# Waits that order the tensor and vector engines over shared PSUM banks in the second block's query/key preparation

A Trainium2 kernel in raw Bass, reviewed for correctness before it was run.

## The reference

~~~python
import math
import jax, jax.numpy as jnp
from jax import lax
import numpy as np
D_MODEL = 1024
BATCH = 1
SEQ = 512
DEPTH = 1
D_MIX = 2 * D_MODEL
D_CONV = D_MIX // 2
D_LRU = D_MIX - D_CONV
CONV_GROUPS = 8
LRU_HEADS = 8
LRU_HEAD_DIM = D_LRU // LRU_HEADS
CONV_KERNEL = 31
SHORT_CONV = 4
LRU_C = 8.0
D_IN = 3 * D_CONV + 2 * D_LRU
EPS = 1e-6
def rmsnorm(x, g):
    xf = x.astype(jnp.float32)
    y = xf * lax.rsqrt(jnp.mean(xf * xf, axis=-1, keepdims=True) + EPS)
    return (y * g.astype(jnp.float32)).astype(x.dtype)
def layernorm(x, g, b):
    xf = x.astype(jnp.float32)
    mu = jnp.mean(xf, axis=-1, keepdims=True)
    var = jnp.mean(jnp.square(xf - mu), axis=-1, keepdims=True)
    y = (xf - mu) * lax.rsqrt(var + EPS)
    return (y * g.astype(jnp.float32) + b.astype(jnp.float32)).astype(x.dtype)
def causal_depthwise_conv(v, w, b):
    k, ch = w.shape
    y = lax.conv_general_dilated(
        v, w.astype(v.dtype)[:, None, :], window_strides=(1,),
        padding=[(k - 1, 0)], dimension_numbers=("NWC", "WIO", "NWC"),
        feature_group_count=ch)
    return y + b.astype(v.dtype)
def linear_scan(a, bx):
    def step(h, inp):
        a_t, b_t = inp
        h = a_t * h + b_t
        return h, h
    h0 = jnp.zeros((a.shape[0], a.shape[2]), jnp.float32)
    _, hs = lax.scan(step, h0, (jnp.swapaxes(a, 0, 1), jnp.swapaxes(bx, 0, 1)))
    return jnp.swapaxes(hs, 0, 1)
def first_inputs(seed: int = 0) -> dict:
    key = jax.random.key(seed)
    ks = jax.random.split(key, 24)
    f32 = jnp.float32
    nrm = lambda k, s, sc: (jax.random.normal(k, s, f32) * sc)
    x = jax.random.normal(ks[0], (BATCH, SEQ, D_MODEL), f32)
    c = jax.random.normal(ks[1], (BATCH, D_MODEL), f32)
    norm_g = 1.0 + nrm(ks[2], (DEPTH, D_MODEL), 0.05)
    mod_w = nrm(ks[3], (DEPTH, D_MODEL, 3 * D_MODEL), 0.5 * D_MODEL ** -0.5)
    mod_b = nrm(ks[4], (DEPTH, 3 * D_MODEL), 0.02)
    w_in = nrm(ks[5], (DEPTH, D_MODEL, D_IN), D_MODEL ** -0.5)
    dw_w = nrm(ks[6], (DEPTH, CONV_KERNEL, D_CONV), CONV_KERNEL ** -0.5)
    dw_b = nrm(ks[7], (DEPTH, D_CONV), 0.02)
    cln_g = 1.0 + nrm(ks[8], (DEPTH, D_CONV), 0.05)
    cln_b = nrm(ks[9], (DEPTH, D_CONV), 0.02)
    pw2_w = nrm(ks[10], (DEPTH, D_CONV, D_CONV), D_CONV ** -0.5)
    pw2_b = nrm(ks[11], (DEPTH, D_CONV), 0.02)
    sc_w = nrm(ks[12], (DEPTH, SHORT_CONV, D_LRU), SHORT_CONV ** -0.5)
    sc_b = nrm(ks[13], (DEPTH, D_LRU), 0.02)
    wr = nrm(ks[14], (DEPTH, LRU_HEADS, LRU_HEAD_DIM, LRU_HEAD_DIM), LRU_HEAD_DIM ** -0.5)
    br = nrm(ks[15], (DEPTH, D_LRU), 0.02)
    wi = nrm(ks[16], (DEPTH, LRU_HEADS, LRU_HEAD_DIM, LRU_HEAD_DIM), LRU_HEAD_DIM ** -0.5)
    bi = nrm(ks[17], (DEPTH, D_LRU), 0.02)
    a0 = jax.random.uniform(ks[18], (DEPTH, D_LRU), f32, 0.9, 0.999)
    s = a0 ** (1.0 / LRU_C)
    lam = jnp.log(s) - jnp.log1p(-s)
    w_out = nrm(ks[19], (DEPTH, D_MIX, D_MODEL), D_MIX ** -0.5)
    final_g = 1.0 + nrm(ks[20], (D_MODEL,), 0.05)
    return {"x": x, "c": c, "norm_g": norm_g, "mod_w": mod_w, "mod_b": mod_b,
            "w_in": w_in, "dw_w": dw_w, "dw_b": dw_b, "cln_g": cln_g, "cln_b": cln_b,
            "pw2_w": pw2_w, "pw2_b": pw2_b, "sc_w": sc_w, "sc_b": sc_b,
            "wr": wr, "br": br, "wi": wi, "bi": bi, "lam": lam,
            "w_out": w_out, "final_g": final_g}
def first_block(x, c, norm_g, mod_w, mod_b, w_in, dw_w, dw_b, cln_g, cln_b,
              pw2_w, pw2_b, sc_w, sc_b, wr, br, wi, bi, lam, w_out, final_g):
    bsz, seq, _ = x.shape
    c_act = jax.nn.silu(c)
    for l in range(DEPTH):
        mod = c_act @ mod_w[l] + mod_b[l]
        shift, scale, gate = jnp.split(mod, 3, axis=-1)
        h = rmsnorm(x, norm_g[l]) * (1.0 + scale[:, None, :]) + shift[:, None, :]
        u = h @ w_in[l]
        cv, cg, cs, lx, ls = jnp.split(
            u, [D_CONV, 2 * D_CONV, 3 * D_CONV, 3 * D_CONV + D_LRU], axis=-1)
        v = cv * jax.nn.sigmoid(cg)
        v = causal_depthwise_conv(v, dw_w[l], dw_b[l])
        v = jax.nn.silu(layernorm(v, cln_g[l], cln_b[l]))
        v = v @ pw2_w[l] + pw2_b[l]
        y_conv = v * jax.nn.silu(cs)
        xs = causal_depthwise_conv(lx, sc_w[l], sc_b[l])
        xh = xs.reshape(bsz, seq, LRU_HEADS, LRU_HEAD_DIM)
        r = jax.nn.sigmoid(jnp.einsum("bshd,hde->bshe", xh, wr[l]).reshape(bsz, seq, D_LRU) + br[l])
        i = jax.nn.sigmoid(jnp.einsum("bshd,hde->bshe", xh, wi[l]).reshape(bsz, seq, D_LRU) + bi[l])
        log_a = (-LRU_C * r.astype(jnp.float32)
                 * jax.nn.softplus(-lam[l].astype(jnp.float32)))
        a = jnp.exp(log_a)
        mult = jnp.sqrt(-jnp.expm1(2.0 * log_a))
        bx = mult * (i * xs).astype(jnp.float32)
        hs = linear_scan(a, bx).astype(x.dtype)
        y_lru = hs * jax.nn.silu(ls)
        y = jnp.concatenate([y_conv, y_lru], axis=-1) @ w_out[l]
        x = x + (1.0 + gate[:, None, :]) * y
    return rmsnorm(x, final_g)
N_META = 16
GRID_W = 64
Q_BLOCK = 128
ROPE_THETA = 10000.0
MLA_HEADS = 4
Q_LORA = 256
KV_LORA = 128
NOPE_DIM = 128
ROPE_DIM = 64
V_DIM = 128
QK_DIM = NOPE_DIM + ROPE_DIM
GQA_HEADS = 4
GQA_KV_HEADS = 2
GQA_DIM = 128
AXIAL_HALF = GQA_DIM // 2
MLA_WIDTH = MLA_HEADS * V_DIM
GQA_WIDTH = GQA_HEADS * GQA_DIM
MIX_WIDTH = MLA_WIDTH + GQA_WIDTH
IN_SPLITS = (Q_LORA, KV_LORA, ROPE_DIM, GQA_HEADS * GQA_DIM, GQA_KV_HEADS * GQA_DIM, GQA_KV_HEADS * GQA_DIM)
IN_COLS = sum(IN_SPLITS)
IN_OFFSETS = tuple(int(o) for o in np.cumsum(IN_SPLITS)[:-1])
N_EXPERTS = 32
TOP_K = 4
D_FF = D_MODEL
SWIGLU_LIMIT = 7.0
SWIGLU_ALPHA = 1.702
RMS_EPS = 1e-6
LN_EPS = 1e-5
DEEPNORM_ALPHA = (2.0 * DEPTH) ** 0.25
DEEPNORM_BETA = (8.0 * DEPTH) ** -0.25
def _rmsnorm(x, g):
    xf = x.astype(jnp.float32)
    y = xf * lax.rsqrt(jnp.mean(xf * xf, axis=-1, keepdims=True) + RMS_EPS)
    return (y * g.astype(jnp.float32)).astype(x.dtype)
def _layernorm(x, g, b):
    xf = x.astype(jnp.float32)
    mu = jnp.mean(xf, axis=-1, keepdims=True)
    var = jnp.mean(jnp.square(xf - mu), axis=-1, keepdims=True)
    y = (xf - mu) * lax.rsqrt(var + LN_EPS)
    return (y * g.astype(jnp.float32) + b.astype(jnp.float32)).astype(x.dtype)
def _rope_cos_sin(pos, dim):
    inv = ROPE_THETA ** (-jnp.arange(0, dim, 2, dtype=jnp.float32) / dim)
    ang = pos.astype(jnp.float32)[:, None] * inv[None, :]
    return jnp.cos(ang)[:, None, :], jnp.sin(ang)[:, None, :]
def _rotate(x, cos, sin):
    xf = x.astype(jnp.float32)
    x1, x2 = jnp.split(xf, 2, axis=-1)
    return jnp.concatenate([x1 * cos - x2 * sin, x1 * sin + x2 * cos], axis=-1).astype(x.dtype)
def _attend(q, k, v, scale):
    s = jnp.einsum('bqkgd,bskd->bkgqs', q, k).astype(jnp.float32) * scale
    p = jax.nn.softmax(s, axis=-1).astype(v.dtype)
    return jnp.einsum('bkgqs,bskd->bqkgd', p, v)
def _blocked_attention(q, k, v, scale):
    B, L, H, Dq = q.shape
    Hk = k.shape[2]
    G = H // Hk
    Dv = v.shape[-1]
    q = q.reshape(B, L, Hk, G, Dq)
    o_meta = _attend(q[:, :N_META], k, v, scale)
    n_blk = (L - N_META) // Q_BLOCK
    qb = q[:, N_META:].reshape(B, n_blk, Q_BLOCK, Hk, G, Dq).transpose(1, 0, 2, 3, 4, 5)
    ob = lax.map(lambda qi: _attend(qi, k, v, scale), qb)
    ob = ob.transpose(1, 0, 2, 3, 4, 5).reshape(B, L - N_META, Hk, G, Dv)
    return jnp.concatenate([o_meta, ob], axis=1).reshape(B, L, H, Dv)
def _mixer(h, pos_1d, row, col, w_in, g_q_a, w_q_b, g_kv_a, w_kv_b, g_q_gqa, g_k_gqa, g_o_mla, g_o_gqa, w_o):
    B, L, _ = h.shape
    z = jnp.einsum('bld,dc->blc', h, w_in)
    q_a, kv_a, k_pe, q_g, k_g, v_g = jnp.split(z, IN_OFFSETS, axis=-1)
    cos1, sin1 = _rope_cos_sin(pos_1d, ROPE_DIM)
    q = jnp.einsum('blr,rc->blc', _rmsnorm(q_a, g_q_a), w_q_b).reshape(B, L, MLA_HEADS, QK_DIM)
    q_m = jnp.concatenate([q[..., :NOPE_DIM], _rotate(q[..., NOPE_DIM:], cos1, sin1)], axis=-1)
    kv = jnp.einsum('blr,rc->blc', _rmsnorm(kv_a, g_kv_a), w_kv_b).reshape(B, L, MLA_HEADS, NOPE_DIM + V_DIM)
    k_rot = _rotate(k_pe[:, :, None, :], cos1, sin1)
    k_m = jnp.concatenate([kv[..., :NOPE_DIM], jnp.broadcast_to(k_rot, (B, L, MLA_HEADS, ROPE_DIM))], axis=-1)
    v_m = kv[..., NOPE_DIM:]
    o_mla = _blocked_attention(q_m, k_m, v_m, QK_DIM ** -0.5).reshape(B, L, MLA_WIDTH)
    cos_r, sin_r = _rope_cos_sin(row, AXIAL_HALF)
    cos_c, sin_c = _rope_cos_sin(col, AXIAL_HALF)
    def axial(t):
        return jnp.concatenate([_rotate(t[..., :AXIAL_HALF], cos_r, sin_r),
                                _rotate(t[..., AXIAL_HALF:], cos_c, sin_c)], axis=-1)
    qg = axial(_rmsnorm(q_g.reshape(B, L, GQA_HEADS, GQA_DIM), g_q_gqa))
    kg = axial(_rmsnorm(k_g.reshape(B, L, GQA_KV_HEADS, GQA_DIM), g_k_gqa))
    vg = v_g.reshape(B, L, GQA_KV_HEADS, GQA_DIM)
    o_gqa = _blocked_attention(qg, kg, vg, GQA_DIM ** -0.5).reshape(B, L, GQA_WIDTH)
    o = jnp.concatenate([_rmsnorm(o_mla, g_o_mla), _rmsnorm(o_gqa, g_o_gqa)], axis=-1)
    return jnp.einsum('blc,cd->bld', o, w_o)
def _clamped_swiglu(hgu):
    x_glu = jnp.minimum(hgu[..., ::2], SWIGLU_LIMIT)
    x_lin = jnp.clip(hgu[..., 1::2], -SWIGLU_LIMIT, SWIGLU_LIMIT)
    return x_glu * jax.nn.sigmoid(SWIGLU_ALPHA * x_glu) * (x_lin + 1.0)
def _moe_sequence(h, w_router, b_router, w_gate_up, b_gate_up, w_down, b_down):
    L = h.shape[0]
    logits = (jnp.einsum('ld,de->le', h, w_router) + b_router).astype(jnp.float32)
    top_val, top_idx = lax.top_k(logits, TOP_K)
    gates = jax.nn.softmax(top_val, axis=-1).astype(h.dtype)
    flat_e = top_idx.reshape(-1)
    order = jnp.argsort(flat_e)
    tok = order // TOP_K
    e_sorted = flat_e[order]
    group_sizes = jnp.bincount(flat_e, length=N_EXPERTS).astype(jnp.int32)
    xs = h[tok]
    hgu = lax.ragged_dot(xs, w_gate_up, group_sizes) + b_gate_up[e_sorted]
    act = _clamped_swiglu(hgu)
    out = lax.ragged_dot(act, w_down, group_sizes) + b_down[e_sorted]
    out = out * gates.reshape(-1)[order][:, None]
    return jax.ops.segment_sum(out, tok, num_segments=L)
def second_inputs(seed: int = 0) -> dict:
    key = jax.random.key(seed)
    ks = jax.random.split(key, 28)
    f32 = jnp.float32
    def nrm(k, shape, scale):
        return jax.random.normal(k, shape, f32) * scale
    def gain(k, shape):
        return 1.0 + 0.05 * jax.random.normal(k, shape, f32)
    Dp = DEPTH
    return {
        'x': jax.random.normal(ks[0], (BATCH, SEQ, D_MODEL), f32),
        'meta_tokens': nrm(ks[1], (N_META, D_MODEL), 1.0),
        'ln_emb_g': gain(ks[2], (D_MODEL,)),
        'ln_emb_b': nrm(ks[3], (D_MODEL,), 0.02),
        'w_in': nrm(ks[4], (Dp, D_MODEL, IN_COLS), D_MODEL ** -0.5),
        'g_q_a': gain(ks[5], (Dp, Q_LORA)),
        'w_q_b': nrm(ks[6], (Dp, Q_LORA, MLA_HEADS * QK_DIM), Q_LORA ** -0.5),
        'g_kv_a': gain(ks[7], (Dp, KV_LORA)),
        'w_kv_b': nrm(ks[8], (Dp, KV_LORA, MLA_HEADS * (NOPE_DIM + V_DIM)), KV_LORA ** -0.5),
        'g_q_gqa': gain(ks[9], (Dp, GQA_DIM)),
        'g_k_gqa': gain(ks[10], (Dp, GQA_DIM)),
        'g_o_mla': gain(ks[11], (Dp, MLA_WIDTH)),
        'g_o_gqa': gain(ks[12], (Dp, GQA_WIDTH)),
        'w_o': nrm(ks[13], (Dp, MIX_WIDTH, D_MODEL), DEEPNORM_BETA * MIX_WIDTH ** -0.5),
        'ln1_g': gain(ks[14], (Dp, D_MODEL)),
        'ln1_b': nrm(ks[15], (Dp, D_MODEL), 0.02),
        'w_router': nrm(ks[16], (Dp, D_MODEL, N_EXPERTS), D_MODEL ** -0.5),
        'b_router': nrm(ks[17], (Dp, N_EXPERTS), 0.01),
        'w_gate_up': nrm(ks[18], (Dp, N_EXPERTS, D_MODEL, 2 * D_FF), D_MODEL ** -0.5),
        'b_gate_up': nrm(ks[19], (Dp, N_EXPERTS, 2 * D_FF), 0.02),
        'w_down': nrm(ks[20], (Dp, N_EXPERTS, D_FF, D_MODEL), DEEPNORM_BETA * D_FF ** -0.5),
        'b_down': nrm(ks[21], (Dp, N_EXPERTS, D_MODEL), 0.02),
        'ln2_g': gain(ks[22], (Dp, D_MODEL)),
        'ln2_b': nrm(ks[23], (Dp, D_MODEL), 0.02),
    }
def second_block(x, meta_tokens, ln_emb_g, ln_emb_b, w_in, g_q_a, w_q_b, g_kv_a, w_kv_b,
              g_q_gqa, g_k_gqa, g_o_mla, g_o_gqa, w_o, ln1_g, ln1_b,
              w_router, b_router, w_gate_up, b_gate_up, w_down, b_down, ln2_g, ln2_b):
    B, S, D = x.shape
    meta = jnp.broadcast_to(meta_tokens.astype(x.dtype)[None], (B, N_META, D))
    h = _layernorm(jnp.concatenate([meta, x], axis=1), ln_emb_g, ln_emb_b)
    L = S + N_META
    rows = S // GRID_W
    pos_1d = jnp.arange(L, dtype=jnp.int32)
    row = jnp.concatenate([jnp.full((N_META,), -1, jnp.int32), jnp.repeat(jnp.arange(rows, dtype=jnp.int32), GRID_W)])
    col = jnp.concatenate([jnp.arange(N_META, dtype=jnp.int32), jnp.tile(jnp.arange(GRID_W, dtype=jnp.int32), rows)])
    for i in range(DEPTH):
        mix = _mixer(h, pos_1d, row, col, w_in[i], g_q_a[i], w_q_b[i], g_kv_a[i], w_kv_b[i],
                     g_q_gqa[i], g_k_gqa[i], g_o_mla[i], g_o_gqa[i], w_o[i])
        h = _layernorm(DEEPNORM_ALPHA * h + mix, ln1_g[i], ln1_b[i])
        moe = lax.map(lambda hs: _moe_sequence(hs, w_router[i], b_router[i], w_gate_up[i],
                                               b_gate_up[i], w_down[i], b_down[i]), h)
        h = _layernorm(DEEPNORM_ALPHA * h + moe, ln2_g[i], ln2_b[i])
    return h[:, N_META:]
def setup_inputs(seed=0):
    out = dict(first_inputs(seed))
    for name, value in second_inputs(seed + 1).items():
        if name != "x":
            out[name + "_2"] = value
    return out
def reference(
    x, c, norm_g, mod_w, mod_b, w_in, dw_w, dw_b, cln_g, cln_b, pw2_w, pw2_b, sc_w, sc_b, wr,
    br, wi, bi, lam, w_out, final_g, meta_tokens_2, ln_emb_g_2, ln_emb_b_2, w_in_2, g_q_a_2,
    w_q_b_2, g_kv_a_2, w_kv_b_2, g_q_gqa_2, g_k_gqa_2, g_o_mla_2, g_o_gqa_2, w_o_2, ln1_g_2,
    ln1_b_2, w_router_2, b_router_2, w_gate_up_2, b_gate_up_2, w_down_2, b_down_2, ln2_g_2,
    ln2_b_2,
):
    x = first_block(
        x, c, norm_g, mod_w, mod_b, w_in, dw_w, dw_b, cln_g, cln_b, pw2_w, pw2_b, sc_w, sc_b,
        wr, br, wi, bi, lam, w_out, final_g,
    )
    return second_block(
        x, meta_tokens_2, ln_emb_g_2, ln_emb_b_2, w_in_2, g_q_a_2, w_q_b_2, g_kv_a_2, w_kv_b_2,
        g_q_gqa_2, g_k_gqa_2, g_o_mla_2, g_o_gqa_2, w_o_2, ln1_g_2, ln1_b_2, w_router_2,
        b_router_2, w_gate_up_2, b_gate_up_2, w_down_2, b_down_2, ln2_g_2, ln2_b_2,
    )
_drawn_inputs = setup_inputs
def setup_inputs(seed=0):
    import zlib
    import numpy as np
    out = dict(_drawn_inputs(seed))
    spreads = {}
    factors = {'dw_b': 4.444,
     'cln_b': 6.888,
     'pw2_b': 3.803,
     'br': 8.0,
     'bi': 4.67,
     'g_q_a_2': 4.67,
     'g_q_gqa_2': 5.606,
     'g_k_gqa_2': 5.089,
     'b_router_2': 3.538,
     'b_gate_up_2': 8.0,
     'b_down_2': 6.41,
     'ln2_b_2': 2.853}
    for name, (base, spread) in spreads.items():
        noise = np.random.default_rng([zlib.crc32(name.encode()), seed]).standard_normal(out[name].shape)
        drawn = base * np.exp(spread * noise) if base else spread * noise
        out[name] = __import__('jax').numpy.asarray(drawn.astype(out[name].dtype))
    for name, factor in factors.items():
        out[name] = (out[name] * factor).astype(out[name].dtype)
    return out
~~~

## The kernel before

This version failed with a data race:

~~~text
PsumBankConflict: PSUM bank conflict (core 0): DVE READ(ps) and the earlier PE WRITE(ps) both use PSUM bank 0, partitions 0-31, and nothing orders them: the earlier instruction is PE instruction #1661 and engine DVE is only synchronized with PE instructions through #1646. Two engines may not access one 2048-byte PSUM bank within the same 32-partition quadrant at the same time, reads included and whether or not their bytes overlap (here partitions 0-127 on PE and 0-127 on DVE): the bank is one single-ported RAM per partition and the hardware does not arbitrate. On trn2 the NEFF runs to completion and NRT reports TRAINIUM_NC_ERROR_TYPE_PSUM_COLLISION (NRT_EXEC_COMPLETED_WITH_ERR, code 1004), a colliding read can return corrupted data and a colliding Activation or DVE write is mostly dropped; measured for every pairing of a PE write, an Activation read or write and a DVE read or write in one block, clean across quadrants and across banks. Order the two with a semaphore wait, or put them on different banks. (neuron-cc's scheduler fences such pairs, in a pass concourse does not run; Tile serializes the accesses to each PSUM bank.)
Prior Instruction I-2718 :  PE Matmult out=[dt.float32@ps_set+256:[[4096, 128], [1, 128]]] in=[dt.float32@const_set:[[858, 128], [1, 128]], dt.float32@arena_set+16800:[[29760, 128], [1, 128]]] start_tensor_calc=True stop_tensor_calc=True is_transpose=True tile_size=(128, 128) tile_position=(0, 0) 
[cut]
~~~

Parts that the change does not touch are left out, as marked.

~~~python
from contextlib import ExitStack
import math
import concourse.bass as bass
from concourse import mybir
F32 = mybir.dt.float32
F32R = mybir.dt.float32r
I32 = mybir.dt.int32
U32 = mybir.dt.uint32
ALU = mybir.AluOpType
ACT = mybir.ActivationFunctionType
AX = mybir.AxisListType
P = 128
D = 1024
KD = D // P
T = 512
TC = T // P
META = 16
L = T + META
LC = TC + 1
TAPS = 31
STAPS = 4
EPS_RMS = 1e-6
EPS_LN2 = 1e-5
ALPHA = 2.0 ** 0.25
E = 32
TOPK = 4
HM = 4
NOPE, ROPE = 128, 64
LIMIT = 7.0
SWALPHA = 1.702
NONE = 4096.0
ITEMS = 64
BLOCKS = E * 4
CHAN = {}
# ... lines 35 to 40 left out
NCHAN = _at
CONST = {}
# ... lines 43 to 47 left out
NCONST = _at
ROWS = {"gate_b": 0, "final_g": 1024, "ln_emb_g": 2048, "ln_emb_b": 3072, "ln1_g": 4096, "ln1_b": 5120, "g_qk": 6144,
        "b_router": 6400, "ln2_g": 6432, "ln2_b": 7456}
NROWS = 8480
RING1 = 3
TILE = 2048
N_MOD, N_IN, N_GATE, N_PW2, N_OUT, N_IN2, N_Q, N_KV, N_O = 8, 20, 4, 4, 8, 6, 1, 1, 4
PLAIN = (0, 3, 4, 5, 6)
PARTED = [n for n in range(N_IN) if n not in PLAIN]
N_INR = len(PARTED)
N_SPLIT = N_INR + N_PW2 + N_OUT + N_IN2
T_IN = N_MOD
T_GATE = T_IN + N_IN - 1
T_PW2 = T_GATE + N_GATE + 1
T_OUT = T_PW2 + N_PW2
T_IN2 = T_OUT + N_OUT
T_Q = T_IN2 + N_IN2
T_KV = T_Q + N_Q
T_O = T_KV + N_KV
N_PHASE1 = T_O + N_O
EXPERT_TILES = 12
SLOTS = 6
CHUNKS = 2 * EXPERT_TILES
SPLITS = 4
PAIRS = CHUNKS // 2
LEAD = SPLITS // 2
FIRST_TAPS = (8, 7, 7, 9, 9, 9, 8, 6)
MERGED = (0, 1)
MADE = [sum(FIRST_TAPS[:j]) for j in range(9)]
ADDED = [sum(max(x - 1, 0) for x in FIRST_TAPS[:j]) for j in range(9)]
# ... lines 78 to 88 left out
def program(nc, a, out, h1_dram, y_dram):
    slot_rows = nc.dram_tensor("slot_rows", (P * BLOCKS, 2), F32, kind="Internal").ap()
    slot_blocks = slot_rows.rearrange("(p b) w -> p b w", b=BLOCKS)
    with ExitStack() as ctx:
        sems = {}
        def sig(name):
            if name not in sems:
                sems[name] = ctx.enter_context(nc.semaphore(name))
            return sems[name]
        def sb(name, shape, dt=F32):
            return ctx.enter_context(nc.sbuf_tensor(name, shape, dt))
        ps = ctx.enter_context(nc.psum_tensor("ps", [P, 8, 512], F32))
# ... lines 101 to 108 left out
        ARENA = 29760
        R_FROM, R_TO = 2048, 27552
        with nc.sbuf_tensor("arena_k", [P, HM * L], F32R) as arena_k:
            pass
        with nc.sbuf_tensor("arena_to_g", [P, R_TO], F32):
            with nc.sbuf_tensor("arena_g", [P, 2 * L], F32R) as arena_g:
                pass
        with nc.sbuf_tensor("arena_head", [P, R_FROM], F32):
            with nc.sbuf_tensor("arena_r", [P, R_TO - R_FROM], F32R) as arena_r:
                pass
        FILL_AT = ARENA - 842
# ... lines 120 to 165 left out
        AT_V, AT_VC = KD * T, KD * T + KD * (T + TAPS - 1)
        AT_Y = AT_VC + KD * T
        AT_SGT = AT_Y + KD * T
        AT_LXB = AT_SGT + 2 * T
        AT_LSIL = AT_LXB + 2 * (T + STAPS - 1) + 2 * T
        AT_LRU = AT_LSIL + 2 * T
# ... lines 172 to 194 left out
        AT_H = m2.at
# ... lines 196 to 269 left out
        SUM_BANK = (2, 0, 6, 4)
# ... lines 271 to 307 left out
        BANK_QN = [4 + j for j in range(HM)]
        ONE = cst("one")
        IDENT = cst("ident")
# ... lines 311 to 321 left out
        def last_use(n):
            if n < T_IN:
                return sig("mod_used"), n + 1 if n < N_MOD - 1 else N_MOD + 3
            if n < T_GATE and n - T_IN in PLAIN:
                return sig("u_ready"), 2 * (n - T_IN) + 2
            if n < T_GATE:
# ... lines 328 to 332 left out
            if n == T_Q:
                return sig("qp_ps"), TC
            if n == T_KV:
                return sig("vm_ps"), LC
            return sig("w_lo"), N_SPLIT + 4 * (n - T_O + 1)
        ORDER = [TC] + list(range(TC))
        Z_UNITS = [(0, t) for t in ORDER] + [(1, t) for t in range(TC)] + [(2, t) for t in range(LC)]
        Z_WIDE = (448, 512, 512)
        Z_BANK = [1, 4, 5, 6, 7] + [4, 5, 6, 7] + [4, 5, 6, 7, 3]
        Z_ENDS = (LC, LC + TC, 2 * LC + TC)
        AT_A, AT_B, AT_C, AT_QP = 0, LC, LC + TC, 2 * LC + TC
        LO_B, LO_QN = LC, LC + TC
        LO_C, LO_KN = [LO_QN + HM + 2 * t for t in range(TC)] + [LO_QN + 3 * HM], [LO_QN + HM + 2 * t + 1 for t in range(TC)]
        LO_QP = LO_QN + 3 * HM + 2
        LO_END = LO_QP + TC
        QP_DONE = [2 * HM + 1 + n for n in (1, 2, 3, 5)]
        HALF = L // 2
        UNITS = [(hh, qt) for qt in range(TC) for hh in range(8)]
        OUT_BANK = (6, 0, 2, 4)
        TURN_BANK = (0, 2, 4, 4)
        BIAS_BANK = (4, 5, 6, 2)
# ... lines 354 to 487 left out
        def _(pool):
# ... lines 489 to 491 left out
            G = nc.gpsimd
# ... lines 493 to 631 left out
        def _(pe):
# ... lines 633 to 653 left out
            def attention(pe):
                mm = nc.tensor.matmul
                def scores(u):
# ... lines 657 to 666 left out
                    for x_, w_ in ((0, 0), (0, 1), (1, 0)):
                        for dst, kk in keys:
                            i = mm(dst, mine[0][x_], mine[1][w_][:, kk], start=((x_, w_) == (0, 0)), stop=(hh >= HM and x_ == 1))
                    if hh < HM:
                        first, part = qpT[qt][-1] if hh >= qpT[qt][-1][0] else qpT[qt][0]
# ... lines 672 to 684 left out
                def weigh(u):
# ... lines 686 to 696 left out
                    i.then_inc(sig("o_ps"), 1)
                pe.wait_ge(sig("qk_lo"), LO_END)
                scores(0)
                scores(1)
# ... lines 701 to 722 left out
            def experts(pe):
# ... lines 724 to 768 left out
                with pe.Fori(0, n_items) as i:
# ... lines 770 to 774 left out
                    def pair(p, banks, lhs, k, start, stop):
                        for n_ in range(2):
                            c = 2 * p + n_
                            pe.wait_ge(sig("hi_ready"), i * CHUNKS + (c + 1))
                            product(c, banks, lhs, k + n_, 0, 0, start and n_ == 0, False)
                            product(c, banks, lhs, k + n_, 1, 0, False, False).then_inc(sig("hi_used"), 1)
                        pe.wait_ge(sig("lo_ready"), i * PAIRS + (LEAD + p + 1))
# ... lines 782 to 784 left out
                    for half in range(2):
# ... lines 786 to 788 left out
                        for p in range(4):
                            if p == 1:
                                if half == 0:
                                    pe.wait_ge(sig("eo_ready"), i + 1)
                                for q in range(2):
                                    mm(ps[:, 2 * half + q, :], eo[:], bgu[:, half * D + q * 512:half * D + (q + 1) * 512], start=False, stop=False)
                            if half == 1 and p == 2:
                                pe.wait_ge(sig("act_ready"), i * 2 + 1)
                                turn(actv[:, 0:512], 6).then_inc(sig("at_ps"), 1)
# ... lines 798 to 840 left out
            THREE = ((0, 0), (1, 0), (0, 1))
# ... lines 842 to 852 left out
            for n in range(N_IN):
# ... lines 854 to 856 left out
                if n in PLAIN:
                    wait_tile(pe, T_IN + n)
                    w = tile(T_IN + n).rearrange("p (k n) -> p k n", k=KD)
                    for half in range(2):
                        for k in range(KD):
                            if n == 0 and half == 0:
                                pe.wait_ge(sig("hT"), k + 1)
                            i = mm(dst[half], w[:, k, half * P:(half + 1) * P], hT[:, k, :], start=(k == 0), stop=(k == KD - 1))
                        i.then_inc(sig("u_ready"), 1)
                else:
                    w = [x.rearrange("p (k n) -> p k n", k=KD) for x in split_tile(PARTED.index(n) - N_INR)]
                    for half in range(2):
                        for k in range(KD):
                            for w_ in range(2):
                                mm(dst[half], w[w_][:, k, half * P:(half + 1) * P], hT_hi[k], start=(k == 0 and w_ == 0), stop=False)
                    for half in range(2):
                        for k in range(KD):
                            if n == PARTED[0] and half == 0:
                                pe.wait_ge(sig("hT_low"), k + 1)
                            i = mm(dst[half], w[0][:, k, half * P:(half + 1) * P], hT_low[k], start=False, stop=(k == KD - 1))
                        i.then_inc(sig("u_ready"), 1)
                if 9 <= n <= 16:
                    lru_gates(pe, n - 9)
                if n == 18:
                    channel_mean(pe)
                    for g in range(N_GATE):
                        if g == 3:
                            channel_var(pe)
                        gate_rows(g)
            pe.wait_ge(sig("u_taken"), N_IN - 1)
            for n in range(N_PW2):
                if n == 1:
                    pe.wait_ge(sig("u_taken"), N_IN)
                w = [x.rearrange("p (k n) -> p k n", k=KD) for x in split_tile(n)]
                for half in range(2):
                    m = 2 * n + half
                    if m >= 4:
                        pe.wait_ge(sig("yconv"), m - 3)
                    for k in range(KD):
                        if m == 0:
                            pe.wait_ge(sig("v_pass"), 3 * KD + k + 1)
                        for w_, x_ in THREE:
                            i = mm(ps[:, m % 4, :], w[w_][:, k, half * P:(half + 1) * P], (vc_hi, vc_lo)[x_][k],
                                   start=(k == 0 and (w_, x_) == (0, 0)), stop=(k == KD - 1 and (w_, x_) == (0, 1)))
                    i.then_inc(sig("pw2_ready"), 1)
            pe.wait_ge(sig("gate1"), 2)
            for n in range(N_OUT):
                half, g = n // 4, n % 4
                w = [x.rearrange("p (k n) -> p k n", k=4) for x in split_tile(N_PW2 + n)]
                if n == 0:
                    pe.wait_ge(sig("yconv"), KD)
                    pe.wait_ge(sig("parts"), KD)
                if n == 2:
                    pe.wait_ge(sig("parts"), 2 * KD)
                def out_product(t, kk):
                    k = 4 * g + kk
                    src = (scs_hi[k], scs_lo[k]) if k < KD else (ylru_hi[k - KD], ylru_lo[k - KD])
                    for x_, w_ in THREE:
                        i = mm(ps[:, 4 * half + t, :], src[x_][:, t * P:(t + 1) * P], w[w_][:, kk, :],
                               start=(k == 0 and (x_, w_) == (0, 0)), stop=(k == 2 * KD - 1 and (x_, w_) == (0, 1)))
                    return i
                if n < N_OUT - 1:
                    for kk in range(4):
                        for t in range(TC):
                            i = out_product(t, kk)
                    i.then_inc(sig("out_used"), 1)
                else:
                    for t in range(TC):
                        for kk in range(4):
                            i = out_product(t, kk)
                        i.then_inc(sig("out_used"), 1)
            def turn_h(i):
                t = ORDER[i]
                r = rows_of(t)
                b = 2 * (i % 2)
                if i == 0:
                    pe.wait_ge(sig("x2"), TC)
                pe.wait_ge(sig("h_ready"), i + 1)
                if i >= 2:
                    pe.wait_ge(sig("hT_lo"), 2 * (i - 1))
                    pe.wait_ge(sig("z"), 1)
                for k in range(KD):
                    dst = ps[:, b, k * META:(k + 1) * META] if t == TC else ps[:, b + k // 4, (k % 4) * P:(k % 4 + 1) * P]
                    m = nc.tensor.transpose(dst, h[0:r, t, k * P:(k + 1) * P], cst("ident", 0, r, r))
                    if k % 4 == 3:
                        m.then_inc(sig("hT2_ps"), 1)
            def z_half(unit, kk):
                g, t = Z_UNITS[unit]
                n = 2 * g + kk
                wd = Z_WIDE[g]
                r = rows_of(t)
                pe.wait_ge(sig("w_lo"), split_count(N_PW2 + N_OUT + n))
                if g == 0:
                    pe.wait_ge(sig("hT_lo"), 2 * unit + 2)
                elif kk == 0 and t < TC:
                    pe.wait_ge(sig("z"), unit - 3)
                w = [x[:, 0:4 * wd].rearrange("p (k n) -> p k n", k=4) for x in split_parts(N_PW2 + N_OUT + n)]
                for q in range(4):
                    k = 4 * kk + q
                    for x_, w_ in THREE:
                        i = mm(ps[0:r, Z_BANK[unit], 0:wd], hz[t][:, x_, k, :], w[w_][:, q, :],
                               start=(k == 0 and (x_, w_) == (0, 0)), stop=(k == KD - 1 and (x_, w_) == (0, 1)))
                if kk == 1:
                    i.then_inc(sig("z_ready"), 1)
                elif unit + 1 == LC:
                    i.then_inc(sig("z_used"), 1)
            def turn_a(o):
                t = ORDER[o]
                r = rows_of(t)
                pe.wait_ge(sig("rotated"), AT_A + o + 1)
                if o >= 1:
                    pe.wait_ge(sig("turned"), o)
                for j in range(4):
                    if j < 2 and t == TC:
                        continue
                    if j == 3 and o >= 1:
                        pe.wait_ge(sig("qk_lo"), o)
                    src = zA[0:r, t, j * P:(j + 1) * P] if j < 3 else kr_two[o % 2][0:r, :]
                    i = nc.tensor.transpose(ps[:, 0, j * P:j * P + r], src, cst("ident", 0, r, r))
                i.then_inc(sig("turned_ps"), 1)
            def turn_heads(t, n_, src, bank, first):
                r = rows_of(t)
                pe.wait_ge(sig("rotated"), first + t + 1)
                if n_ == 4 and t >= 1:
                    pe.wait_ge(sig("qk_lo"), LO_B + t)
                if n_ == 2 and t >= 2:
                    pe.wait_ge(sig("qk_lo"), LO_C[t - 2] + 1)
                for j in range(n_):
                    i = nc.tensor.transpose(ps[:, bank, j * P:j * P + r], src[0:r, j * P:(j + 1) * P], cst("ident", 0, r, r))
                i.then_inc(sig("turned_ps"), 1)
            turn_h(0)
            turn_h(1)
            z_half(0, 0)
            z_half(1, 0)
            z_half(0, 1)
            z_half(1, 1)
            turn_h(2)
            for i in range(2, LC):
                z_half(i, 0)
                if i + 1 < LC:
                    turn_h(i + 1)
                z_half(i, 1)
            for t in range(TC):
                z_half(LC + t, 0)
                if t >= 2:
                    turn_a(t - 2)
            for t in range(TC):
                z_half(LC + t, 1)
                if t < 3:
                    turn_a(t + 2)
            def turn_b(t):
                turn_heads(t, 4, rot[:, t % 2 * 512:t % 2 * 512 + 512], 1, AT_B)
            for t in range(LC):
                z_half(LC + TC + t, 0)
                if t in (2, 4):
                    turn_b(t // 2 - 1)
            for t in range(LC):
                z_half(LC + TC + t, 1)
                if t in (0, 2):
                    turn_b(t // 2 + 2)
            wait_tile(pe, T_Q)
            wq = tile(T_Q)[:, 0:1536].rearrange("p (k n) -> p k n", k=2)
            pe.wait_ge(sig("turned"), LC)
            for j in range(HM):
                pe.wait_ge(sig("z"), LC + TC + j + 1)
                for k in range(2):
                    i = mm(ps[:, BANK_QN[j], :], wq[:, k, j * 192:j * 192 + P], qanT[:, k, :], start=(k == 0), stop=(k == 1))
                i.then_inc(sig("qkn_ps"), 1)
            pe.wait_ge(sig("qk_lo"), LO_B + TC)
            for t in range(TC):
                for k in range(2):
                    i = mm(ps[:, t // 2, t % 2 * 256:(t % 2 + 1) * 256], qanT[:, k, t * P:(t + 1) * P],
                           wq[:, k, :].rearrange("p (h n) -> p h n", h=HM)[:, :, P:192], start=(k == 0), stop=(k == 1))
                i.then_inc(sig("qp_ps"), 1)
            wait_tile(pe, T_KV)
            wkv = tile(T_KV)[:, 0:D]
            pe.wait_ge(sig("z"), 2 * LC + TC)
            def values(t):
                r = rows_of(t)
                if t < TC:
                    pe.wait_ge(sig("qk_lo"), LO_KN[t] + 1)
                else:
                    pe.wait_ge(sig("qk_lo"), LO_C[TC] + 1)
                bank = BANK_QN[t] if t < TC else 2
                mm(ps[0:r, bank, :], kvanT[:, t * P:t * P + r],
                   wkv.rearrange("p (h n) -> p h n", h=HM)[:, :, P:256], start=True, stop=True).then_inc(sig("vm_ps"), 1)
            for t in range(LC):
                turn_heads(t, 2, rot[:, t % 4 * 256:t % 4 * 256 + 256], 2 + t % 2, AT_C)
                if t < HM:
                    pe.wait_ge(sig("qk_lo"), LO_QN + t + 1)
                    mm(ps[:, BANK_QN[t], :], wkv[:, t * 256:t * 256 + P], kvanT[:, 0:T], start=True, stop=True).then_inc(sig("qkn_ps"), 1)
                if t >= 1:
                    values(t - 1)
            pe.wait_ge(sig("qk_lo"), LO_C[TC - 1] + 1)
            for j in range(HM):
                i = mm(ps[:, 3, j * META:(j + 1) * META], wkv[:, j * 256:j * 256 + P], kvanT[:, T:L], start=True, stop=True)
            i.then_inc(sig("qkn_ps"), 1)
            values(TC)
            for t in range(TC):
                pe.wait_ge(sig("rotated"), AT_QP + t + 1)
                pe.wait_ge(sig("vm"), t + 1)
                for j in range(HM):
                    i = nc.tensor.transpose(ps[:, BANK_QN[t], j * P:(j + 1) * P], qrot[:, t % 2, j * P:(j + 1) * P], IDENT)
                i.then_inc(sig("qpT_ps"), 1)
            pe.wait_ge(sig("vm"), LC)
            attention(pe)
            def mixed(n, t):
                if n < 2 or t == 0:
                    pe.wait_ge(sig("w_lo"), N_SPLIT + 4 * (n + 1))
                pe.wait_ge(sig("oT_lo"), 2 * (t + 1))
                half, g = n % 2, n // 2
                w = [x.rearrange("p (k n) -> p k n", k=4) for x in mix_parts(n)]
                for kk in range(4):
                    k = 4 * g + kk
                    for x_, w_ in THREE:
                        i = mm(ps[:, OUT_BANK[t] + half, :], oT[t][:, x_, k, :], w[w_][:, kk, :],
                               start=(k == 0 and (x_, w_) == (0, 0)), stop=(k == KD - 1 and (x_, w_) == (0, 1)))
                return i
            def turn_h1(t):
# ... lines 1076 to 1115 left out
        def _(act):
            A = nc.scalar.activation
# ... lines 1118 to 1264 left out
            def a_out(o):
# ... lines 1266 to 1272 left out
                st.link(A(kvanT[:, tk], ps[:, 0, 2 * P:2 * P + r], ACT.Copy, scale=ch("g_kv_a")))
                A(krT[:, tk], ps[:, 0, 3 * P:3 * P + r], ACT.Copy).then_inc(sig("turned"), 1)
            def b_out(t):
                act.wait_ge(sig("turned_ps"), AT_B + t + 1)
                A(qgT[:, :, t * P:(t + 1) * P], ps[:, 1, :].rearrange("p (h n) -> p h n", h=4), ACT.Copy).then_inc(sig("turned"), 1)
            def c_out(t):
                r = rows_of(t)
                act.wait_ge(sig("turned_ps"), AT_C + t + 1)
                A(kgT[:, :, t * P:t * P + r], ps[:, 2 + t % 2, 0:256].rearrange("p (h n) -> p h n", h=2)[:, :, 0:r], ACT.Copy).then_inc(sig("turned"), 1)
            nc.scalar.preload_act_table_set("natural_log_exp_and_others")
            W_Z = N_PW2 + N_OUT
# ... lines 1284 to 1358 left out
            def probs(u):
# ... lines 1360 to 1364 left out
                A(pr[:, u % 2, :].rearrange("p (a b) -> p a b", a=2), ps[:, 2 * (u % 2):2 * (u % 2) + 2, 0:HALF], ACT.Exp,
                  bias=nmaxs[:, u:u + 1], scale=scale, accum_out=psums[:, u:u + 1]).then_inc(sig("prob"), 1)
            def turned(u):
                act.wait_ge(sig("probT_ps"), u + 1)
                if u >= 2:
# ... lines 1370 to 1402 left out
            for u in range(len(UNITS)):
                if u + 1 < len(UNITS):
                    probs(u + 1)
                turned(u)
                if 2 <= u < 10:
                    mix_high(u - 2)
                if u % 8 == 1 and u >= 9:
                    o_scale(u // 8 - 1)
                if u >= len(UNITS) - 2:
# ... lines 1412 to 1496 left out
        def _(dve):
            V = nc.vector
# ... lines 1499 to 1532 left out
            def one_tap(j, bank):
# ... lines 1534 to 1537 left out
                acc = ps[:, 4 + j % 4, :] if in_bank[j] else vc[:, j, :]
                in_bank[j] = bank and (q < TAPS - 1 or j in MERGED)
                dst = ps[:, 4 + j % 4, :] if in_bank[j] else vc[:, j, :]
                if q == FIRST_TAPS[j] and j in MERGED:
                    dve.wait_ge(sig("u_taken"), j + 1)
                    i = V.tensor_scalar(dst, src, w, None, ALU.mult)
                else:
# ... lines 1545 to 1548 left out
                    i = V.scalar_tensor_tensor(dst, src, w, acc, ALU.mult, ALU.add)
                if q == TAPS - 1 and j in MERGED:
                    st.link(i)
                    dve.wait_ge(sig("tap_added"), ADDED[j + 1])
# ... lines 1553 to 1559 left out
            def conv_taps(count, n=KD + 1, bank=False):
                for _ in range(count):
                    two = [j for j in range(KD) if next_tap[j] < TAPS and (j < n or j == n and j in MERGED)][:2]
                    if not two:
                        return
                    one_tap(two[1] if len(two) == 2 and two[0] == last_j[0] else two[0], bank)
            def weights_low(s):
                dve.wait_ge(sig("w_hi"), split_count(s))
# ... lines 1568 to 1720 left out
            W_Z = N_PW2 + N_OUT
# ... lines 1722 to 1746 left out
                sq = sq_two[unit % 2]
                if unit >= 2:
                    dve.wait_ge(sig("z_ss"), unit - 1)
                st.link(V.tensor_tensor(sq[0:r, 0:n_ * P], x, x, ALU.mult))
                i = V.tensor_reduce(ss[0:r, t, at:at + n_], sq[0:r, 0:n_ * P].rearrange("p (g n) -> p g n", g=n_), AX.X, ALU.add)
                if g == 0:
                    st.link(i)
                    st.link(V.tensor_tensor(ss[0:r, t, 0:1], ss[0:r, t, 0:1], ss[0:r, t, 1:2], ALU.add))
                    i = V.tensor_scalar(ss[0:r, t, 0:1], ss[0:r, t, 0:1], 0.5, None, ALU.mult)
                i.then_inc(sig("z_ss"), 1)
            rope = rtmp[:, 0, :]
            rope2 = rtmp[:, 1, :]
            def rotate(dst1, dst2, x1, x2_, cos, sin, t1, t2, signal=None):
                st.go(V.tensor_tensor(t1, x1, cos, ALU.mult))
                st.link(V.tensor_tensor(t2, x2_, sin, ALU.mult))
                st.link(V.tensor_tensor(dst1, t1, t2, ALU.subtract))
                st.go(V.tensor_tensor(t1, x1, sin, ALU.mult))
                st.link(V.tensor_tensor(t2, x2_, cos, ALU.mult))
                i = V.tensor_tensor(dst2, t1, t2, ALU.add)
                if signal is None:
                    st.link(i)
                else:
                    i.then_inc(signal, 1)
            def rotate_a(o):
                t = ORDER[o]
                r = rows_of(t)
                dve.wait_ge(sig("z_rstd"), o + 1)
                if o >= 2:
                    dve.wait_ge(sig("turned_ps"), o - 1)
                if t < TC:
                    st.go(V.tensor_scalar(zA[0:r, t, 0:256], zA[0:r, t, 0:256], ss[0:r, t, 0:1], None, ALU.mult))
                st.go(V.tensor_scalar(zA[0:r, t, 256:384], zA[0:r, t, 256:384], ss[0:r, t, 2:3], None, ALU.mult))
                c1, s1 = tab[0:r, t, 0:32], tab[0:r, t, 32:64]
                kr = kr_two[o % 2][0:r, :]
                x1, x2_ = zA[0:r, t, 384:416], zA[0:r, t, 416:448]
                rotate(kr[:, 0:32], kr[:, 32:64], x1, x2_, c1, s1, rope[0:r, 0:32], rope2[0:r, 0:32])
                V.tensor_copy(kr[:, 64:128], kr[:, 0:64]).then_inc(sig("rotated"), 1)
            def rotate_heads(unit):
                g, t = Z_UNITS[unit]
                r = rows_of(t)
                z, n_, at, col0, first, two = ((zB, 4, 0, 0, AT_B, 2), (zC, 2, 4, P, AT_C, 4))[g - 1]
                dve.wait_ge(sig("z_rstd"), unit + 1)
                dve.wait_ge(sig("turned_ps"), first + max(t + 1 - two, 0))
                for q in range(n_):
                    st.go(V.scalar_tensor_tensor(z[0:r, t, q * P:(q + 1) * P], z[0:r, t, q * P:(q + 1) * P], ss[0:r, t, 3 + at + q:4 + at + q],
                                                 qk_rows[0:r, col0:col0 + P], ALU.mult, ALU.mult))
                st.wait()
                zz_ = z[0:r, t, 0:n_ * P].rearrange("p (h a b n) -> p h a b n", h=n_, a=2, b=2)
                rr = rot[0:r, t % two * n_ * P:(t % two + 1) * n_ * P].rearrange("p (h a b n) -> p h a b n", h=n_, a=2, b=2)
                t1 = rope[0:r, 0:n_ * 64].rearrange("p (h a n) -> p h a n", h=n_, a=2)
                t2 = rope2[0:r, 0:n_ * 64].rearrange("p (h a n) -> p h a n", h=n_, a=2)
                cc = tab[0:r, t, 64:128].rearrange("p (o a n) -> p o a n", o=1, a=2).to_broadcast([r, n_, 2, 32])
                sn = tab[0:r, t, 128:192].rearrange("p (o a n) -> p o a n", o=1, a=2).to_broadcast([r, n_, 2, 32])
                rotate(rr[:, :, :, 0, :], rr[:, :, :, 1, :], zz_[:, :, :, 0, :], zz_[:, :, :, 1, :], cc, sn, t1, t2, sig("rotated"))
            z_sums(0)
            z_sums(1)
            h_low(4)
            z_sums(2)
            weights_low(W_Z + 2)
            z_sums(3)
            weights_low(W_Z + 3)
            z_sums(4)
            weights_low(W_Z + 4)
            dve.wait_ge(sig("tab_in"), 32)
            dve.wait_ge(sig("rows2_in"), 16)
            def lo_of(low_, ps_, high_):
                V.tensor_tensor(low_, ps_, high_, ALU.subtract).then_inc(sig("qk_lo"), 1)
            def kr_low(o):
                t = ORDER[o]
                tk = slice(t * P, t * P + rows_of(t))
                dve.wait_ge(sig("turned"), o + 1)
                lo_of(krT_lo[:, tk], ps[:, 0, 3 * P:3 * P + rows_of(t)], krT[:, tk])
            def qg_low(t):
                dve.wait_ge(sig("turned"), AT_B + t + 1)
                tk = slice(t * P, (t + 1) * P)
                lo_of(qgT_lo[:, :, tk], ps[:, 1, :].rearrange("p (h n) -> p h n", h=4), qgT[:, :, tk])
            def kg_low(t):
                r = rows_of(t)
                dve.wait_ge(sig("turned"), AT_C + t + 1)
                for g in range(2):
                    i = V.tensor_tensor(kgT_lo[g][:, t * P:t * P + r], ps[:, 2 + t % 2, g * P:g * P + r], kgT[:, g, t * P:t * P + r], ALU.subtract)
                i.then_inc(sig("qk_lo"), 1)
            def qn_low(j):
                dve.wait_ge(sig("qkn"), j + 1)
                lo_of(qnT_lo[:, j, :], ps[:, BANK_QN[j], :], qnT[:, j, :])
            def kn_low(j):
                dve.wait_ge(sig("qkn"), HM + j + 1)
                lo_of(knT_lo[:, j, 0:T], ps[:, BANK_QN[j], :], knT[:, j, 0:T])
            def qp_low(t):
                dve.wait_ge(sig("qkn"), QP_DONE[t])
                for first, part in qpT[t]:
                    lower = part[ROPE:P]
                    i = V.tensor_tensor(lower, rope_ps(t, first, part)[ROPE:P], lower, ALU.subtract)
                i.then_inc(sig("qk_lo"), 1)
            def rotate_qp(t):
                dve.wait_ge(sig("qp_ps"), t + 1)
                qv = ps[:, t // 2, t % 2 * 256:(t % 2 + 1) * 256].rearrange("p (h b n) -> p h b n", h=HM, b=2)
                dv = qrot[:, t % 2, :].rearrange("p (h d b n) -> p h d b n", h=HM, d=2, b=2)
                c1 = tab[:, t, 0:32].rearrange("p (o n) -> p o n", o=1).to_broadcast([P, HM, 32])
                s1 = tab[:, t, 32:64].rearrange("p (o n) -> p o n", o=1).to_broadcast([P, HM, 32])
                t1 = rope[:, 0:128].rearrange("p (h n) -> p h n", h=HM)
                t2 = rope2[:, 0:128].rearrange("p (h n) -> p h n", h=HM)
                both = lambda x: x.rearrange("p h (o n) -> p h o n", o=1).to_broadcast([P, HM, 2, 32])
                st.go(V.tensor_tensor(t1, qv[:, :, 0, :], c1, ALU.mult))
                st.link(V.tensor_tensor(t2, qv[:, :, 1, :], s1, ALU.mult))
                if t >= 2:
                    dve.wait_ge(sig("qpT_ps"), t - 1)
                st.link(V.tensor_tensor(dv[:, :, :, 0, :], both(t1), both(t2), ALU.subtract))
                st.go(V.tensor_tensor(t1, qv[:, :, 0, :], s1, ALU.mult))
                st.link(V.tensor_tensor(t2, qv[:, :, 1, :], c1, ALU.mult))
                V.tensor_tensor(dv[:, :, :, 1, :], both(t1), both(t2), ALU.add).then_inc(sig("rotated"), 1)
                dve.wait_ge(sig("rotated"), AT_QP + t + 1)
            for i in range(LC):
                rotate_a(i)
                dve.wait_ge(sig("rotated"), AT_A + i + 1)
                if i >= 2:
                    kr_low(i - 2)
            def rotate_b(t):
                rotate_heads(LC + t)
                dve.wait_ge(sig("rotated"), AT_B + t + 1)
            def rotate_c(t):
                rotate_heads(LC + TC + t)
                dve.wait_ge(sig("rotated"), AT_C + t + 1)
            z_sums(LC)
            kr_low(3)
            z_sums(LC + 1)
            kr_low(4)
            rotate_b(0)
            z_sums(LC + 2)
            rotate_b(1)
            z_sums(LC + 3)
            weights_low(W_Z + 5)
            qg_low(0)
            rotate_b(2)
            qg_low(1)
            rotate_b(3)
            qg_low(2)
            z_sums(LC + TC)
            z_sums(LC + TC + 1)
            rotate_c(0)
            qg_low(3)
            for t in range(LC - 1):
                if t >= 1:
                    rotate_c(t)
                if t + 2 < LC:
                    z_sums(LC + TC + t + 2)
            for j in range(HM):
                qn_low(j)
            rotate_c(LC - 1)
            for t in range(TC):
                kg_low(t)
                kn_low(t)
                if t >= 1:
                    rotate_qp(t - 1)
            kg_low(TC)
            dve.wait_ge(sig("qkn"), 2 * HM + 1)
            lo_of(knT_lo[:, :, T:L], ps[:, 3, 0:HM * META].rearrange("p (h n) -> p h n", h=HM), knT[:, :, T:L])
            rotate_qp(TC - 1)
            for t in range(TC):
                qp_low(t)
            def nmax(u):
                hh, qt = UNITS[u]
                scale = (NOPE + ROPE) ** -0.5 if hh < HM else P ** -0.5
                dve.wait_ge(sig("scores_ps"), u + 1)
                st.link(V.tensor_reduce(nmaxs[:, u:u + 1], ps[:, 2 * (u % 2):2 * (u % 2) + 2, 0:HALF], AX.XY, ALU.max))
                V.tensor_scalar(nmaxs[:, u:u + 1], nmaxs[:, u:u + 1], -scale, None, ALU.mult).then_inc(sig("nmax"), 1)
            def output(u):
                hh, qt = UNITS[u]
                dve.wait_ge(sig("prob"), u + 1)
                st.link(V.reciprocal(psums[:, u:u + 1], psums[:, u:u + 1]))
                dve.wait_ge(sig("o_ps"), u + 1)
                V.tensor_scalar(o_tok[:, qt, hh * P:(hh + 1) * P], ps[:, 6 + u % 2, 0:P], psums[:, u:u + 1], None, ALU.mult).then_inc(sig("o_taken"), 1)
            def mix_low(i):
                n, kk = i // 4, i % 4
                dve.wait_ge(sig("w_hi"), N_SPLIT + i + 1)
                c_ = slice(kk * 512, (kk + 1) * 512)
                hi, lo = mix_parts(n)
                if kk == 0:
                    mix_free(dve, n)
                V.scalar_tensor_tensor(lo[:, c_], tile(T_O + n)[:, c_], ch("g_o", 4 * (n // 2) + kk), hi[:, c_], ALU.mult, ALU.subtract).then_inc(sig("w_lo"), 1)
            def o_norm(t):
                dve.wait_ge(sig("o_rstd"), t + 1)
                dve.wait_ge(sig("o_taken"), 8 * (t + 1))
                for g in range(2):
                    V.tensor_scalar(o_tok[:, t, g * 512:(g + 1) * 512], o_tok[:, t, g * 512:(g + 1) * 512],
                                    o_rstd[:, 2 * t + g:2 * t + g + 1], None, ALU.mult).then_inc(sig("o_norm"), 1)
            def oT_low(t):
                for q in range(2):
                    dve.wait_ge(sig("oT"), 2 * t + q + 1)
                    V.tensor_tensor(oT[t][:, 1, 4 * q:4 * q + 4, :], ps[:, TURN_BANK[t] + q, :].rearrange("p (k n) -> p k n", k=4),
                                    oT[t][:, 0, 4 * q:4 * q + 4, :], ALU.subtract).then_inc(sig("oT_lo"), 1)
            nmax(0)
            nmax(1)
            for u in range(len(UNITS)):
# ... lines 1941 to 1943 left out
                if 3 <= u < 11:
                    mix_low(u - 3)
                if u % 8 == 2 and u >= 10:
                    o_norm(u // 8 - 1)
                if u >= len(UNITS) - 2:
# ... lines 1949 to 2161 left out
def _tables():
# ... lines 2163 to 2167 left out
    colm = np.concatenate([np.tile(np.arange(64), T // 64), np.arange(META)])
# ... lines 2169 to 2171 left out
def _constants():
# ... lines 2173 to 2184 left out
    put("over_t", (np.tile([1, 2, 3], E) * P - NONE)[None, :])
# ... lines 2186 to 2195 left out
def kernel(**inputs):
# ... lines 2197 to 2224 left out
    for k, v in arrays.items():
        feeds[f"in_{k}"] = np.ascontiguousarray(v)
        a[k] = nc.dram_tensor(f"in_{k}", feeds[f"in_{k}"].shape, F32, kind="ExternalInput").ap()
    h1_dram = nc.dram_tensor("h1_rows", (T, D), F32, kind="Internal").ap()
    y_dram = nc.dram_tensor("y_rows", (TOPK * T, D), F32, kind="Internal").ap()
    out = nc.dram_tensor("out_0", (T, D), F32, kind="ExternalOutput").ap()
# ... lines 2231 to 2234 left out
~~~

## The change

The change orders tensor-engine writes and vector-engine reads by whole PSUM bank instead of by column range. `turn_a` now waits for the previous tile's low-part subtraction before any of its transposes enters bank 0. `rotate_qp` waits until both query products that share its bank are finished. Tiles, banks and arithmetic stay as they were.

~~~diff
--- before.py
+++ after.py
@@ -964,14 +964,12 @@
                 t = ORDER[o]
                 r = rows_of(t)
                 pe.wait_ge(sig("rotated"), AT_A + o + 1)
                 if o >= 1:
-                    pe.wait_ge(sig("turned"), o)
+                    pe.wait_ge(sig("qk_lo"), o)
                 for j in range(4):
                     if j < 2 and t == TC:
                         continue
-                    if j == 3 and o >= 1:
-                        pe.wait_ge(sig("qk_lo"), o)
                     src = zA[0:r, t, j * P:(j + 1) * P] if j < 3 else kr_two[o % 2][0:r, :]
                     i = nc.tensor.transpose(ps[:, 0, j * P:j * P + r], src, cst("ident", 0, r, r))
                 i.then_inc(sig("turned_ps"), 1)
             def turn_heads(t, n_, src, bank, first):
@@ -1838,9 +1836,9 @@
                     lower = part[ROPE:P]
                     i = V.tensor_tensor(lower, rope_ps(t, first, part)[ROPE:P], lower, ALU.subtract)
                 i.then_inc(sig("qk_lo"), 1)
             def rotate_qp(t):
-                dve.wait_ge(sig("qp_ps"), t + 1)
+                dve.wait_ge(sig("qp_ps"), t // 2 * 2 + 2)
                 qv = ps[:, t // 2, t % 2 * 256:(t % 2 + 1) * 256].rearrange("p (h b n) -> p h b n", h=HM, b=2)
                 dv = qrot[:, t % 2, :].rearrange("p (h d b n) -> p h d b n", h=HM, d=2, b=2)
                 c1 = tab[:, t, 0:32].rearrange("p (o n) -> p o n", o=1).to_broadcast([P, HM, 32])
                 s1 = tab[:, t, 32:64].rearrange("p (o n) -> p o n", o=1).to_broadcast([P, HM, 32])
~~~

## The check

The check is the build for the chip, then a run in the instruction-level simulator with its race detector on. The run must end, and the outputs must be finite and agree with the reference within bounds. The ways it can end:

A. it passes
B. a data race: two accesses to the same memory (SBUF, PSUM or DRAM) that nothing orders, a PSUM bank conflict among them
C. a semaphore race: a wait that different increments can meet, or an increment or clear that is not ordered with a wait and can change what the wait sees
D. deadlock or hang: instructions wait on each other for ever, whether the build finds the cycle, the simulator stops, or the run times out
E. NaN or inf turns up in an output or on the way
F. wrong values: finite, but they differ from the reference by more than the check allows
G. a read of memory that was never written or still holds another tile's data, or an access out of bounds
H. the build refuses the kernel: no space, an operand or instruction that the hardware rules do not allow, or a check of the builder such as low-precision accumulation
I. the chip stops the program with an error

## The review, before the run

**Bank 0, `turn_a` against `a_out` and `kr_low`.** The reported pair was the j=2 transpose of one tile against `kr_low` of the tile before. The Trainium skill ("PSUM — Partial Sum Buffer") says two engines must be kept apart per bank and 32-partition quadrant, whatever the columns.
- PE now runs `pe.wait_ge(sig("qk_lo"), o)` before j=0.
- `kr_low(o-1)` itself waits `turned >= o`, so the dropped `turned` wait is implied and the ACT reads stay covered.
- The old code needed the same count at j=3, and `turned_ps` rises only after the last transpose. No new cycle arises here.
- DVE reaches `kr_low(0)` in trip i=2, and `rotate_a(3)` needs `turn_a(1)`, which needs only that. Safe.

**Banks 0 and 1, query rope products.** Products t=0,1 share bank 0 and t=2,3 share bank 1. `t // 2 * 2 + 2` gives waits of 2, 2, 4, 4. PE issues all four products after `qk_lo >= LO_B + TC` = 9 with no wait between them. This is safe and cannot hang.

**Other banks in this stretch.**
- Bank 1: `turn_b(t)` waits for `qg_low(t-1)`. Safe.
- Banks 2/3: `turn_heads` waits for `kg_low(t-2)`. The key tail waits for `kg_low(3)`, and `values(TC)` for `kg_low(4)`. Conflict-free.
- Banks 4–7: the first z group is gated by `hT_lo`; the later z groups, qn, kn, values and qpT are each gated by `z`, `qk_lo` or `vm`. Conflict-free.
- `rot` slots: two for b and four for c, guarded by `turned_ps`. Safe.

**Semaphore counts.** `qk_lo` is raised by DVE in this order:
- kr: 5
- qg: 4, reaching 9
- qn: 4, reaching 13
- alternating kg/kn for t=0..3: 8, reaching 21
- `kg_low(4)`: 22
- tail: 23
- qp: 4, reaching 27

This agrees with `LO_C[4]` = 21, `LO_QP` = 23 and `LO_END` = 27.

**Least trusted: DVE's order around `rotate_qp(2)` against PE's order around `values(TC)`.** With TC=4, trip t=3 of the DVE loop runs `kg_low(3)`, `kn_low(3)`, `rotate_qp(2)`. Only after the loop comes `kg_low(TC)`.

`qrot` has two slots, so `rotate_qp(2)` executes `dve.wait_ge(sig("qpT_ps"), t - 1)`, which is `qpT_ps >= 1`. DVE stops there with `qk_lo` at 21.

The first `qpT_ps` increment belongs to PE's last transpose loop. Before that loop PE finishes the key tail and calls `values(TC)`. That call takes the else branch, `pe.wait_ge(sig("qk_lo"), LO_C[TC] + 1)`, which is `qk_lo >= 22`. Only `kg_low(4)` raises the count to 22, and on DVE it sits behind `rotate_qp(2)`.

So DVE waits for PE's `qpT_ps`, and PE waits for DVE's `qk_lo`. Both queues run in program order, and no other visible line raises either semaphore. ACT cannot break the cycle, since it raises neither.

PE does get that far:
- `turn_heads(4)` needs `kg_low(2)`.
- `values(3)` needs `kn_low(3)`, count 21, which is reached.
- The tail needs `kg_low(3)`, count 20.

The earlier version carried the same order but stopped at the bank conflict in `turn_a`, well before this point. The change touches neither side of the cycle. Moving `kg_low(TC)` ahead of `rotate_qp(2)`, or moving `values(TC)` behind the first `qpT` transpose, would open it.

**Numerics and layout.** No operand, shape or dtype changes. Attention and expert code lies past the stall and cannot be what fails first.

Chances: A 4%, B 6%, C 1%, D 86%, E 0.5%, F 1.5%, G 0.5%, H 0.3%, I 0.2%.

Forecast: D

## The result

The version deadlocked.

~~~text
DeadlockException: Deadlock detected!
simulate(): machine quiescent with 25 timeline(s) still parked — deadlock:
  core 0 I-168: parked on SemWait { wait: SyncWait { sync_type: semaphore, id: 114, ant_name: Some("vm_ps"), wait_mode: sem_ge_imm, wait_value: Some(5), wait_reg: None }, receive_overhead_ns: 0 }
  core 0 I-3012: parked on DeviceAcquire { device: Engine { engine: PE, component: WAIT_STAGE }, role: OTHER, parts: DeviceParts { mask: 65535, mode: 0 } }
  core 0 I-3012: parked on SemWait { wait: SyncWait { sync_type: semaphore, id: 188, ant_name: Some("qk_lo"), wait_mode: sem_ge_imm, wait_value: Some(22), wait_reg: None }, receive_overhead_ns: 29 }
  core 0 I-3014: parked on DeviceAcquire { device: Engine { engine: PE, component: WAIT_STAGE }, role: OTHER, parts: DeviceParts { mask: 65535, mode: 0 } }
  core 0 I-5318: parked on SemWait { wait: SyncWait { sync_type: semaphore, id: 114, ant_name: Some("vm_ps"), wait_mode: sem_ge_imm, wait_value: Some(5), wait_reg: None }, receive_overhead_ns: 8 }
  core 0 I-5320: parked on DeviceAcquire { device: Engine { engine: Activation, component: WAIT_STAGE }, role: OTHER, parts: DeviceParts { mask: 65535, mode: 0 } }
  core 0 I-5322: parked on DeviceAcquire { device: Engine { engine: Activation, component: WAIT_STAGE }, role: OTHER, parts: DeviceParts { mask: 65535, mode: 0 } }
  core 0 I-5324: parked on DeviceAcquire { device: Engine { engine: Activation, component: WAIT_STAGE }, role: OTHER, parts: DeviceParts { mask: 65535, mode: 0 } }
  core 0 I-5326: parked on DeviceAcquire { device: Engine { engine: Activation, component: WAIT_STAGE }, role: OTHER, parts: DeviceParts { mask: 65535, mode: 0 } }
  core 0 I-5327: parked on DeviceAcquire { device: Engine { engine: Activation, component: WAIT_STAGE }, role: OTHER, parts: DeviceParts { mask: 65535, mode: 0 } }
  core 0 I-5329: parked on DeviceAcquire { device: Engine { engine: Activation, component: WAIT_STAGE }, role: OTHER, parts: DeviceParts { mask: 65535, mode: 0 } }
  core 0 I-5331: parked on DeviceAcquire { device: Engine { engine: Activation, component: WAIT_STAGE }, role: OTHER, parts: DeviceParts { mask: 65535, mode: 0 } }
  core 0 I-5333: parked on DeviceAcquire { device: Engine { engine: Activation, component: WAIT_STAGE }, role: OTHER, parts: DeviceParts { mask: 65535, mode: 0 } }
  core 0 I-620: parked on SemWait { wait: SyncWait { sync_type: semaphore, id: 145, ant_name: Some("o_taken"), wait_mode: sem_ge_imm, wait_value: Some(32), wait_reg: None }, receive_overhead_ns: 8 }
[cut]
~~~

## The repair

A later version passed the same check. Against the failing version:

~~~diff
--- before.py
+++ after.py
@@ -1888,25 +1888,27 @@
                     rotate_c(t)
                 if t + 2 < LC:
                     z_sums(LC + TC + t + 2)
             for j in range(HM):
                 qn_low(j)
             rotate_c(LC - 1)
             for t in range(TC):
                 kg_low(t)
                 kn_low(t)
-                if t >= 1:
+                if t in (1, 2):
                     rotate_qp(t - 1)
             kg_low(TC)
             dve.wait_ge(sig("qkn"), 2 * HM + 1)
             lo_of(knT_lo[:, :, T:L], ps[:, 3, 0:HM * META].rearrange("p (h n) -> p h n", h=HM), knT[:, :, T:L])
-            rotate_qp(TC - 1)
-            for t in range(TC):
+            rotate_qp(2)
+            qp_low(0)
+            rotate_qp(3)
+            for t in range(1, TC):
                 qp_low(t)
             def nmax(u):
                 hh, qt = UNITS[u]
                 scale = (NOPE + ROPE) ** -0.5 if hh < HM else P ** -0.5
                 dve.wait_ge(sig("scores_ps"), u + 1)
                 st.link(V.tensor_reduce(nmaxs[:, u:u + 1], ps[:, 2 * (u % 2):2 * (u % 2) + 2, 0:HALF], AX.XY, ALU.max))
                 V.tensor_scalar(nmaxs[:, u:u + 1], nmaxs[:, u:u + 1], -scale, None, ALU.mult).then_inc(sig("nmax"), 1)
             def output(u):
                 hh, qt = UNITS[u]
~~~

## Which parts matter

Each of these was run through the same check:

- only the part of the repair at lines 1897 to 1897 (from `if t >= 1:`) of the failing version: deadlocked, as before
- only the part of the repair at lines 1902 to 1903 (from `rotate_qp(TC - 1)`) of the failing version: deadlocked, as before

## Why

The fault is an order of calls on DVE that forms a cycle with the order of calls on PE, through `qk_lo` and `qpT_ps`.

**DVE in code order.** The closing loop `for t in range(TC):` runs `kg_low(t)`, `kn_low(t)` and, under `if t >= 1:`, `rotate_qp(t - 1)`. With `TC` = 4, the last trip ends with `rotate_qp(2)`. Only after the loop comes `kg_low(TC)`. Inside `rotate_qp(2)` stands `dve.wait_ge(sig("qpT_ps"), t - 1)`, that is `qpT_ps >= 1`. It protects the first of the two `qrot` slots from being overwritten before PE has transposed it.

**PE in code order.** After its five-trip loop PE issues the four key-tail products, then `values(TC)`, and only then the loop that ends with `i.then_inc(sig("qpT_ps"), 1)`. `values(TC)` takes the branch `pe.wait_ge(sig("qk_lo"), LO_C[TC] + 1)`.

**The arithmetic.** `LO_QN` is `LC + TC` = 9 and `LO_C[TC]` is `LO_QN + 3*HM` = 21, so the wait is for 22. DVE raises `qk_lo` 5 times for kr, 4 for qg, 4 for qn, and 8 for the kg/kn pairs of trips 0 to 3. That makes 21. The 22nd increment belongs to `kg_low(TC)`.

So DVE waits in `rotate_qp(2)` for PE's first `qpT_ps`. That lies behind `values(TC)`, which waits for the increment that lies behind `rotate_qp(2)`.

**The tool's message.** It shows `qk_lo` parked at `wait_value: Some(22)`, with PE's wait stage held. No other visible PE wait has that value. The two waiters on `vm_ps` at 5 are downstream, because `values(TC)` is the fifth product to raise `vm_ps`.

DVE's own parked line is not among those printed. PE stands beyond `values(3)`, which needs 21, so DVE has finished `kn_low(3)` and has not finished `kg_low(TC)`.

**The change under review.** It contributes neither side of the cycle. PE issues all four `qp_ps` products earlier, with no wait between them, so the larger `qp_ps` counts do not stop DVE. The new `qk_lo` wait in `turn_a` was passed. The order existed in the version before, which stopped at a bank conflict. That the older version would have deadlocked otherwise was not run.

**The repair.**
- `if t in (1, 2):` takes `rotate_qp(2)` out of the loop.
- The added `rotate_qp(2)` after the tail subtraction puts it back behind `kg_low(TC)`. DVE then raises 22 with no need of `qpT_ps`, PE passes `values(TC)`, and the transposes can release the slot.

This is a cure. The waits that guard the data stay, and only their order changes.

The part runs show that neither place of this repair is enough alone:
- **Lines 1902–1903 alone:** the loop still calls `rotate_qp(2)` ahead of `kg_low(TC)`, so the same cycle stands.
- **Line 1897 alone:** `rotate_qp(2)` disappears altogether. By the code, the original cycle opens. `rotated` then reaches at most `AT_QP` + 3, while `rotate_qp(3)` ends by waiting for `AT_QP` + 4, which nobody raises. Its tool text is not printed, so this stall is counted from the code.

The repair also moves `qp_low(0)` ahead of `rotate_qp(3)`. No run separates that move. From the visible lines, the one wait in `rotate_qp(3)` on PE work not already done is `qpT_ps >= 2`, and PE's transposes do not wait for `qp_low`. Whether lines left out on ACT need the move is not settled. Keeping `for t in range(TC): qp_low(t)` after `rotate_qp(2)` and `rotate_qp(3)` was not run.

## On a chip

Yes, by the code: both engines would sit on semaphore waits that nothing can satisfy, and the run would end in an execution timeout. The Trainium skill ("Debugging Trainium Hangs") lists an unsatisfiable set of semaphore waits among the usual causes of a hang. No chip run is shown.

## The review in hindsight

The review was right in both letter and cause. The deciding step was to place both calls in their engine's program order: "DVE stops there with `qk_lo` at 21", against PE's `values(TC)`, whose wait it worked out as `qk_lo >= 22`. The tool reported that very value.

Two things carried it. It counted every `qk_lo` increment in DVE order and did not stop when the totals agreed with `LO_C[4]`. It also followed the two-slot `qrot` guard to the PE loop that raises `qpT_ps`, then asked what stands before that loop. It checked that PE can get as far as `values(TC)`, so the stall was placed rather than guessed.

It separated the change from the cycle and did not let the correct bank fixes speak for the whole kernel. Its first remedy, `kg_low(TC)` ahead of `rotate_qp(2)`, is the order the passing version has. Its second, moving `values(TC)` behind the first `qpT` transpose, was not run.

## What to carry to other kernels

When a change clears an early failure, trace the code behind it as if it were new, because the failing run may not have reached it. For a buffer with few slots, find the wait that guards slot reuse, then list in program order what the releasing engine must pass before it can release. If one of those waits needs an increment that the waiting engine issues later, the two deadlock even though every semaphore total agrees. When a call is moved out of a loop, make both edits together: here each half alone still deadlocked.
